# A change to a kernel

A Trainium2 kernel in raw Bass. Each change is traced through the code before it is run; then its result is given, and at the end why.

## The inputs

From the reference program:

~~~python
D_MODEL = 1024
BATCH = 1
SEQ = 256
DEPTH = 1
ATT_HEADS = 8
ATT_HEAD_DIM = 64
ATT_WIDTH = ATT_HEADS * ATT_HEAD_DIM
MOBA_BLOCK = 256
MOBA_TOPK = 3
MOBA_QBLOCK = 16
ROPE_THETA = 10000.0
HGRN_HEADS = 4
HGRN_KEY_DIM = 128
HGRN_VAL_DIM = 128
HGRN_FDIM = HGRN_HEADS * HGRN_KEY_DIM
HGRN_VDIM = HGRN_HEADS * HGRN_VAL_DIM
HGRN_CHUNK = 64
N_EXPERTS = 32
TOP_K = 4
D_EXPERT = 1024
SWIGLU_LIMIT = 7.0
SWIGLU_ALPHA = 1.702
MOE_BLOCK = 128
RMS_EPS = 1e-6
NEG = -1e30
IN_WIDTHS = [ATT_WIDTH, ATT_WIDTH, ATT_WIDTH,
             HGRN_FDIM, HGRN_FDIM, HGRN_VDIM, HGRN_VDIM,
             D_MODEL, D_MODEL]
D_IN = sum(IN_WIDTHS)
IN_SPLITS = list(np.cumsum(IN_WIDTHS)[:-1].tolist())
kernel_name = 'hybrid_moba_hgrn2_moe_block'
_drawn_inputs = setup_inputs
def setup_inputs(seed: int = 0) -> dict:
    key = jax.random.key(seed)
    ks = jax.random.split(key, 16)
    f32 = jnp.float32
    nrm = lambda k, shape, s: jax.random.normal(k, shape, f32) * s
    return {
        'x': jax.random.normal(ks[0], (BATCH, SEQ, D_MODEL), f32),
        'norm1_w': 1.0 + nrm(ks[1], (DEPTH, D_MODEL), 0.02),
        'w_in': nrm(ks[2], (DEPTH, D_MODEL, D_IN), D_MODEL ** -0.5),
        'moba_up': nrm(ks[3], (DEPTH, ATT_WIDTH, D_MODEL), ATT_WIDTH ** -0.5),
        'hgrn_lb_logits': nrm(ks[4], (DEPTH + 1, HGRN_FDIM), 0.1),
        'hgrn_norm_w': 1.0 + nrm(ks[5], (DEPTH, HGRN_VDIM), 0.02),
        'hgrn_up': nrm(ks[6], (DEPTH, HGRN_VDIM, D_MODEL), HGRN_VDIM ** -0.5),
        'w_out': nrm(ks[7], (DEPTH, D_MODEL, D_MODEL), D_MODEL ** -0.5),
        'norm2_w': 1.0 + nrm(ks[8], (DEPTH, D_MODEL), 0.02),
        'router_w': nrm(ks[9], (DEPTH, D_MODEL, N_EXPERTS), D_MODEL ** -0.5),
        'router_b': nrm(ks[10], (DEPTH, N_EXPERTS), 0.01),
        'w_gate_up': nrm(ks[11], (DEPTH, N_EXPERTS, D_MODEL, 2 * D_EXPERT), D_MODEL ** -0.5),
        'b_gate_up': nrm(ks[12], (DEPTH, N_EXPERTS, 2 * D_EXPERT), 0.01),
        'w_down': nrm(ks[13], (DEPTH, N_EXPERTS, D_EXPERT, D_MODEL), D_EXPERT ** -0.5),
        'b_down': nrm(ks[14], (DEPTH, N_EXPERTS, D_MODEL), 0.01),
        'final_norm_w': 1.0 + nrm(ks[15], (D_MODEL,), 0.02),
    }
def setup_inputs(seed=0):
    import zlib
    import numpy as np
    out = dict(_drawn_inputs(seed))
    spreads = {}
    factors = {'hgrn_lb_logits': 3.13,
     'hgrn_norm_w': 2.697,
     'b_gate_up': 8.0,
     'b_down': 8.0,
     'final_norm_w': 2.867}
    for name, (base, spread) in spreads.items():
        noise = np.random.default_rng([zlib.crc32(name.encode()), seed]).standard_normal(out[name].shape)
        drawn = base * np.exp(spread * noise) if base else spread * noise
        out[name] = __import__('jax').numpy.asarray(drawn.astype(out[name].dtype))
    for name, factor in factors.items():
        out[name] = (out[name] * factor).astype(out[name].dtype)
    return out
~~~

## The kernel

This version passes the check below. Parts that the changes do not touch are left out, as marked.

~~~python
import concourse.bass as bass
from concourse import mybir
from contextlib import ExitStack
F32 = mybir.dt.float32
F32R = mybir.dt.float32r
I32 = mybir.dt.int32
ALU = mybir.AluOpType
ACT = mybir.ActivationFunctionType
AX = mybir.AxisListType
P = 128
T = 256
TT = T // P
D = 1024
KD = D // P
HEADS, DH = 8, 64
GH, GK = 4, 128
CHUNK = 64
# ... lines 18 to 20 left out
ROUNDS = T // CAP
# ... lines 22 to 25 left out
BANKS = 8
# ... lines 27 to 30 left out
RING = 3
QA, KA, VA, QB, FB, IB, GB, GA0, GA1, GB0, GB1 = range(11)
LEVELS = [6, 5, 4, 3, 2, 1, 0]
NMASK = 7
DIAG = 6
# ... lines 36 to 48 stand in the diff
    n = AT_PIECE[what, j]
    who = PIECES[n][2]
    return who, sum(1 for p in PIECES[:n + 1] if p[2] == who)
def bank_units():
    u = [("rows", "dve")] + [(f"xT{tt}{j}", "act" if j else "dve") for tt in range(TT) for j in range(2)]
    u += [("f0", "act"), ("f1", "act"), ("q0", "dve"), ("q1", "dve")]
    u += [("qa0", "act"), ("D", "dve"), ("qa1", "act"), ("L6", "act"), ("X", "act")]
    u += [("ka0", "act"), ("L5", "dve"), ("ka1", "act"), ("L4", "dve"), ("va0", "act"), ("L3", "dve"), ("va1", "act")]
    u += [("L2", "dve"), ("ib0", "act"), ("L1", "dve"), ("ib1", "act"), ("L0", "dve"), ("g0", "act"), ("g1", "act")]
# ... lines 58 to 70 left out
UNITS = bank_units()
AT_UNIT = {name: n for n, (name, _) in enumerate(UNITS)}
# ... lines 73 to 76 left out
class Steps:
    def __init__(self, eng, own):
        self.eng, self.own, self.count, self.last = eng, own, {}, None
    def did(self, ins, sem=None, by=1):
        sem = self.own if sem is None else sem
        key = sem.name
        self.count[key] = self.count.get(key, 0) + by
        ins.then_inc(sem, by)
        self.last = (sem, self.count[key])
    def settle(self):
        self.eng.wait_ge(*self.last)
def hybrid_block(nc, A, out):
    ctx = ExitStack()
    with ctx:
        def sb(name, shape, dt=F32):
            return ctx.enter_context(nc.sbuf_tensor(name, shape, dt))
        def sem(name):
            return ctx.enter_context(nc.semaphore(name))
        with ExitStack() as early:
            def over(name, pages, dt=F32R):
                return early.enter_context(nc.sbuf_tensor(name, [P, 1024 * pages], dt))[:]
            hT_hi = over("hT_hi", 2).rearrange("p (k t) -> p k t", k=KD)
            mix_hi = over("mix_hi", 2)
# ... lines 100 to 113 stand in the diff
            later.enter_context(nc.sbuf_tensor("skip_m0", [P, 1024 * 7], F32))
            bias_parts = later.enter_context(nc.sbuf_tensor("bias_parts", [P, 1024], F32R))[:]
            later.enter_context(nc.sbuf_tensor("skip_m6", [P, 1024 + 768], F32))
# ... lines 117 to 119 left out
        S = sb("S", [P, 8, 4096])
        X = sb("X", [P, TT, D])
        CST = sb("CST", [P, 1152])
        MSK = sb("MSK", [P, NMASK, CHUNK], I32)
# ... lines 124 to 145 left out
        AT = page(14).rearrange("p (g f t) -> p g f t", g=2 * GH, f=2)
        CT = page(15)[:, 0:512].rearrange("p (h t) -> p h t", h=GH)
        gT, oT, sq, rms = page(9), page(12), page(13), page(8)
# ... lines 149 to 152 left out
        VI = mpage(2, 2).rearrange("p (a t n) -> p a t n", a=2, t=TT)
        va, ib = VI[:, 0], VI[:, 1]
        mixT = mpage(2, 2).rearrange("p (k t) -> p k t", k=KD)
        HT = mpage(4, 2).rearrange("p (k t) -> p k t", k=KD)
        HT1 = mpage(8, 2).rearrange("p (k t) -> p k t", k=KD)
# ... lines 158 to 202 left out
        def hi_part(where):
            buf, j = where
            if buf == "Q":
                return hi_a[:, 1024 * j:1024 * j + 1024].rearrange("p (k n) -> p k n", k=4)
            return {"A": hi_a, "B": hi_b, "C": hi_c}[buf][:, 2048 * j:2048 * j + 2048].rearrange("p (k n) -> p k n", k=KD)
        def raw_part(what, j, lo=False):
            s, kn = LOADS.index(what) % RING, 4 if what in ("mu", "hu") else KD
            whole = w_lo[s].rearrange("p (k n) -> p k n", k=kn) if lo else (wr4 if kn == 4 else wr8)[s]
            return whole[:, :, 256 * j:256 * j + 256]
        PS = [ctx.enter_context(nc.psum_tensor(f"PS{b}", [P, 512], F32)) for b in range(BANKS)]
# ... lines 213 to 215 left out
        def bank(name):
            return PS[AT_UNIT[name] % BANKS]
        x_loaded = [sem(f"x_loaded{tt}") for tt in range(TT)]
        small_loaded, lmask_loaded, n2w_loaded = sem("small_loaded"), sem("lmask_loaded"), sem("n2w_loaded")
        w_loaded = [sem(f"w_loaded{s}") for s in range(RING)]
        moe_small_loaded, bias_loaded, fw_loaded = sem("moe_small_loaded"), sem("bias_loaded"), sem("fw_loaded")
        bias_hi_ready, bias_ready = sem("bias_hi_ready"), sem("bias_ready")
# ... lines 223 to 229 stand in the diff
        lb_in_ready, lb_ready = sem("lb_in_ready"), sem("lb_ready")
        diff_ready, decay_ready, kq_ready, kx_ready, qk_ready = (
            sem(n) for n in ("diff_ready", "decay_ready", "kq_ready", "kx_ready", "qk_ready"))
        q_roped, k_roped = sem("q_roped"), sem("k_roped")
        dx_ready, dx_exp, mix_step = sem("dx_ready"), sem("dx_exp"), sem("mix_step")
        round_moved, fin_step = sem("round_moved"), sem("fin_step")
        smax_ready, exp_ready, prob_ready = sem("smax_ready"), sem("exp_ready"), sem("prob_ready")
        osq_ready, rms_ready, sig_ready, yb_ready, mix_ready = (
            sem(n) for n in ("osq_ready", "rms_ready", "sig_ready", "yb_ready", "mix_ready"))
# ... lines 239 to 244 left out
        ident_loaded = sem("ident_loaded")
        hi_ready, lo_ready = sem("hi_ready"), {"dve": sem("lo_ready_dve"), "pool": sem("lo_ready_pool")}
# ... lines 247 to 253 stand in the diff
        weights_used = sem("weights_used")
        selw_ready = sem("selw_ready")
# ... lines 256 to 262 left out
        def filled(eng, name):
            eng.wait_ge(bank_filled, AT_UNIT[name] + 1)
        def wait_drained(eng, name):
            who, n = drained(name)
            eng.wait_ge(drained_by[who], n)
        wi = A["w_in"].rearrange("l (k p) n -> p (l k) n", p=P)
        load_src = {"mu": A["moba_up"].rearrange("l (k p) n -> p (l k) n", p=P),
# ... lines 270 to 283 left out
        def slot_src(e, m):
            src = wgu[e + m // 4, m % 4] if m < 8 else wdn[e + (m - 8) // 2, m % 2]
            return src[0] if len(src.shape) == 3 else src
        def form_lo(eng, tensor_tensor, what, j):
            n = AT_PIECE[what, j]
            eng.wait_ge(hi_ready, n + 1)
            tensor_tensor(raw_part(what, j, lo=True), raw_part(what, j), hi_part(PIECES[n][3]),
                          ALU.subtract).then_inc(lo_ready[PIECES[n][2]], 1)
        block = ctx.enter_context(nc.Block())
        @block.sync
        def _(sp):
            for tt in range(TT):
                sp.dma_start(X[:, tt, :], A["x"][0, tt * P:(tt + 1) * P, :]).then_inc(x_loaded[tt], 16)
            sp.dma_start(CST[:, 0:128], A["cst"][:, 0:128]).then_inc(ident_loaded, 16)
            def load(e, j, m):
                slot = ring(j, m)[0]
                sp.dma_start(slots[slot], slot_src(e, m)).then_inc(slot_loaded[slot], 16)
            for n, what in enumerate(LOADS):
                if what == GB1:
                    load(0, 0, 9)
                if what == "mu":
                    filled(sp, "kT1")
                    load(0, 0, 0)
# ... lines 307 to 312 stand in the diff
                dst = wr4[s] if what in ("mu", "hu") else wr8[s]
                if n == 0:
                    sp.dma_start(dst[:, :, 0:256], load_src[what][:, :, 0:256]).then_inc(first_loaded, 16)
                    sp.dma_start(dst[:, :, 256:512], load_src[what][:, :, 256:512]).then_inc(w_loaded[s], 16)
                else:
                    sp.dma_start(dst, load_src[what]).then_inc(w_loaded[s], 16)
                if n == 1:
# ... lines 320 to 331 stand in the diff
            def used(p, m):
                if m >= 8 and m % 2:
                    sp.wait_ge(y_filled, p * 2 + (m - 8) // 2 + 1)
                elif m % 4 == 3:
                    sp.wait_ge(gu_filled, (p * 2 + m // 4) * 2 + 2)
                else:
                    sp.wait_ge(weights_used, p * 8 + (m - m // 4 if m < 8 else 6 + (m - 8) // 2) + 1)
            def load_pair(p, e, j, stop=12):
                for m in range(stop):
                    used(p + (m - SLOTS) // 12, (m - SLOTS) % 12)
                    load(e, j, m)
            for m in (10, 11):
                used(0, m - SLOTS)
                load(0, 0, m)
            with sp.Fori(0, 2) as c:
# ... lines 347 to 357 left out
            sp.wait_ge(rounds_ready, 1)
# ... lines 359 to 372 left out
            for n, (tt, half) in enumerate(((0, 0), (0, 1), (1, 0))):
                c = slice(512 * half, 512 * half + 512)
                sp.wait_ge(out_ready, n + 1)
                sp.dma_start(out[0, tt * P:(tt + 1) * P, c], XN[:, tt, c]).then_inc(out_stored, 16)
            sp.wait_ge(out_stored, 16 * 2 * TT)
        @block.gpsimd
        def _(pool):
# ... lines 380 to 382 left out
            nc.gpsimd.memset(reset.rearrange("p (c t) -> p c t", t=CHUNK)[:, :, 0:1], 0.0).then_inc(pool_ready, 1)
            nc.gpsimd.memset(page(14), 0.0).then_inc(pool_ready, 1)
            pool.wait_ge(cst_loaded, 16)
            for raw, units, done in ((qraw, "qa", q_roped), (kraw, "ka", k_roped)):
                for tt in range(TT):
# ... lines 388 to 394 left out
                    for f in range(2):
                        nc.gpsimd.tensor_tensor(t1[:, :, f, :], r4[:, :, f, :], cs, ALU.mult)
                        ins = nc.gpsimd.tensor_tensor(t2[:, :, f, :], r4[:, :, 1 - f, :], sn, ALU.mult)
                    st.did(ins)
# ... lines 399 to 404 stand in the diff
            for r0, n, name in ((0, 8, "norm1_w"), (8, 8, "hgrn_lb_logits"), (16, 4, "hgrn_norm_w")):
                se.dma_start(ROWS[r0:r0 + n, :], A[name].rearrange("a (r c) -> (a r) c", c=P)).then_inc(small_loaded, 16)
            with nc.allow_non_contiguous_dma(reason="8-byte pieces, once"):
                se.dma_start(n2w.rearrange("p (s k) -> p s k", k=2),
                             A["norm2_w"].rearrange("l (s p k) -> p (l s) k", p=P, k=2)).then_inc(n2w_loaded, 16)
            def root(dst, src, scale):
                return nc.scalar.activation(dst, src, ACT.Sqrt, bias=eps, scale=scale)
# ... lines 412 to 420 left out
            def copy_out(name, dst, src=None):
                filled(se, name)
                st.did(nc.scalar.copy(dst, bank(name)[:] if src is None else src), drained_by["act"])
            def round_hi(what, j):
                n = AT_PIECE[what, j]
                if PIECES[n][4]:
                    filled(se, PIECES[n][4])
                m = LOADS.index(what)
                se.wait_ge(w_loaded[m % RING], 16 * (m // RING + 1))
                st.did(nc.scalar.copy(hi_part(PIECES[n][3]), raw_part(what, j)), hi_ready)
            wait_drained(se, "rows")
            for tt in range(TT):
                filled(se, f"xT{tt}1")
                for a in range(4):
                    ins = nc.scalar.activation(HT1[:, 4 + a, P * tt:P * tt + P], bank(f"xT{tt}1")[:, P * a:P * a + P],
                                               ACT.Copy, scale=n1w[:, 4 + a:5 + a])
                st.did(ins, drained_by["act"])
            wait_drained(se, "xT10")
# ... lines 439 to 460 stand in the diff
                d4 = DD[n % 2].rearrange("p (b f t) -> p b f t", f=2, t=h)
                late = bcum.rearrange("p (b f t) -> p b f t", f=2, t=h) if lv == 6 else d4
# ... lines 463 to 466 left out
            bl = h3(bcum)[:, :, CHUNK - 1:T:CHUNK]
# ... lines 468 to 472 left out
            nc.scalar.activation(dx[:, :, CHUNK:2 * CHUNK], dx[:, :, CHUNK:2 * CHUNK], ACT.Exp)
            st.did(nc.scalar.activation(dx[:, :, 2 * CHUNK:3 * CHUNK], h3(bcum)[:, :, 2 * CHUNK:3 * CHUNK], ACT.Exp), dx_exp)
# ... lines 475 to 477 left out
            for j in range(2):
                round_hi(VA, j)
            se.wait_ge(pool_ready, 2)
            copy_out("L6", AT[0:CHUNK, :, 1, :], bank("L6")[0:CHUNK, :].rearrange("p (g t) -> p g t", t=CHUNK))
            copy_out("X", CT.rearrange("p h t -> p (h t)"))
# ... lines 483 to 486 left out
            for j in range(2):
                round_hi(IB, j)
# ... lines 489 to 491 left out
            copy_out("va1", va[:, 1, :])
            for j in range(2):
# ... lines 494 to 499 stand in the diff
                name, dst, j = gates[n]
                copy_out(name, dst[:, 512 * j:512 * j + 512])
# ... lines 502 to 511 left out
            def probs_out(h):
                copy_out(f"pT{h}", PT[:, h, :], bank(f"pT{h}")[:, 0:384])
# ... lines 514 to 517 left out
            for j in range(2):
                filled(se, f"o{j}")
                nc.scalar.activation(sq[:, 512 * j:512 * j + 512], bank(f"o{j}")[:], ACT.Square).then_inc(osq_ready, 1)
                st.did(nc.scalar.copy(oT[:, 512 * j:512 * j + 512], bank(f"o{j}")[:]), drained_by["act"])
# ... lines 522 to 534 left out
            round_hi(*GATES[9][1:])
            for j in range(2):
                filled(se, f"ms{j}")
                st.did(root(rms[:, 512 * j:512 * j + 512], bank(f"ms{j}")[:], 1.0 / GK), drained_by["act"])
            probs_out(6)
            probs_out(7)
            for dst, src in ((RW.rearrange("p (s k) e -> p s (k e)", k=2),
                              A["router_w"].rearrange("l (s p k) e -> p (l s) (k e)", p=P, k=2)),
                             (RB, A["router_b"].to_broadcast([P, E]))):
                se.dma_start(dst, src).then_inc(router_loaded, 16)
            st.did(nc.scalar.activation(sq[:], gT[:], ACT.Sigmoid), sig_ready)
            st.did(nc.scalar.activation(gaT[:], gaT[:], ACT.Sigmoid), sig_ready)
            gate_out(8)
            for j in range(2):
                round_hi("mu", j)
            for j in range(2):
# ... lines 551 to 565 stand in the diff
                if j == 3:
                    round_hi("wo1", 1)
                se.wait_ge(mix_step, j + 1)
                st.did(nc.scalar.copy(mix_hi[:, 2 * j:2 * j + 2, :], mixT[:, 2 * j:2 * j + 2, :]), mix_hi_ready)
            se.wait_ge(mix_ready, 1)
            b_gu = A["b_gate_up"][0].rearrange("e (g n) -> g e n", g=2)
            for x in range(4):
                se.dma_start(bias_raw[E * x:E * x + E, :], b_gu[x % 2]).then_inc(bias_loaded, 16)
            for n in range(2):
                for tt in range(TT):
                    c = slice(512 * n, 512 * n + 512)
# ... lines 577 to 589 left out
            nc.scalar.copy(nm4, nm4).then_inc(y_ready, 1)
            wait_drained(se, "rt")
            se.dma_start(FW, A["final_norm_w"].unsqueeze(0).to_broadcast([P, D])).then_inc(fw_loaded, 16)
# ... lines 593 to 596 left out
            se.dma_start(DN_B, A["b_down"][0]).then_inc(moe_small_loaded, 16)
# ... lines 598 to 602 left out
            def drain_y(i, b):
# ... lines 604 to 606 left out
                nc.scalar.copy(Y[rows, 512:1024], multi[64:128, :]).then_inc(y_ready, 1)
            def pair(p, last=False):
                expert(p * 2, 0)
                se.wait_ge(selT_filled, p + 1)
                nc.scalar.copy(selT, gath[:, 0:T]).then_inc(selT_drained, 1)
                expert(p * 2 + 1, 1)
                drain_y(p * 2, 0)
                if last:
                    se.wait_ge(y_filled, p * 2 + 2)
                    nc.scalar.copy(Y[64:128, 0:512], multi[0:64, :]).then_inc(y_ready, 1)
# ... lines 617 to 650 left out
        def _(ve):
# ... lines 652 to 663 left out
            drain("rows", v.tensor_copy(COLS[:, 0:20], bank("rows")[:, 0:20]))
# ... lines 665 to 673 left out
            def weighted_T(name, tt, j, w, dst):
                filled(ve, name)
                drain(name, v.tensor_tensor(dst[:, 4 * j:4 * j + 4, P * tt:P * tt + P],
                                            bank(name)[:].rearrange("p (k t) -> p k t", k=4),
                                            w[:, 4 * j:4 * j + 4].unsqueeze(2).to_broadcast([P, 4, P]), ALU.mult))
            for tt in range(TT):
                weighted_T(f"xT{tt}0", tt, 0, n1w, HT1)
            def lo(what, j):
                form_lo(ve, v.tensor_tensor, what, j)
            ve.wait_ge(hT_hi_ready, 1)
            st.did(v.tensor_tensor(hT_lo, HT1, hT_hi, ALU.subtract), hT_lo_ready)
            ve.wait_ge(lb_ready, 1)
            st.did(v.tensor_scalar(lbm, lbd, 1.0, None, ALU.add))
            st.settle()
            st.did(v.reciprocal(lb, lbm))
            st.settle()
# ... lines 690 to 705 stand in the diff
                drain(f"q{j}", v.tensor_tensor(qs[:, c], bank(f"q{j}")[:], sgq[:, c], ALU.mult))
            st.settle()
            ve.wait_ge(logf_ready, 1)
            ve.wait_ge(pool_ready, 1)
            st.did(v.tensor_tensor_scan(bcum[:], reset, logf[:], 0.0, ALU.mult, ALU.add), dec_in_ready)
# ... lines 711 to 738 left out
            def cross_differences():
                b3, dx = h3(bcum), h3(KX)
                C = CHUNK
                st.did(v.tensor_tensor(dx[:, :, C:2 * C], b3[:, :, 2 * C - 1:2 * C].to_broadcast([P, GH, C]),
                                       b3[:, :, C:2 * C], ALU.subtract), dx_ready)
            def cross_factors():
                kx, kq, k3, q3 = (h3(a) for a in (KX, KQ[0], kf, qs))
                dx = h3(KX)
                C = CHUNK
                ve.wait_ge(dx_exp, 1)
                v.tensor_tensor(kx[:, :, C:2 * C], k3[:, :, C:2 * C], dx[:, :, C:2 * C], ALU.mult)
                v.tensor_tensor(kx[:, :, 2 * C:3 * C], q3[:, :, 2 * C:3 * C], dx[:, :, 2 * C:3 * C], ALU.mult)
                ve.wait_ge(dec_ready, 1)
                v.tensor_tensor(kx[:, :, 0:C], kq[:, :, 0:C], dec[:, 0:4].unsqueeze(2).to_broadcast([P, GH, C]), ALU.mult)
                st.did(v.tensor_tensor(kx[:, :, 3 * C:4 * C], kq[:, :, 3 * C:4 * C],
                                       dec[:, 4:8].unsqueeze(2).to_broadcast([P, GH, C]), ALU.mult), kx_ready)
            def take_level(name, m):
                filled(ve, name)
                drain(name, v.copy_predicated(AT[:, :, 0, :], MSK[:, m, :].unsqueeze(1).to_broadcast([P, 8, CHUNK]),
                                              bank(name)[:].rearrange("p (g t) -> p g t", t=CHUNK)))
# ... lines 759 to 761 left out
            differences(1)
            lo(KA, 0)
# ... lines 764 to 770 stand in the diff
            differences(2)
            st.settle()
            cross_factors()
# ... lines 774 to 779 stand in the diff
            for n in range(1, len(LEVELS)):
                if n + 2 < len(LEVELS):
# ... lines 782 to 785 left out
                if n == 2:
                    for j in range(2):
                        lo(IB, j)
                if n == 4:
                    for j in range(2):
                        lo(GB, j)
            def softmax_max(h):
# ... lines 793 to 796 left out
                drain(f"sc{h}", v.tensor_tensor(s, bank(f"sc{h}")[:, 0:384], amask, ALU.add))
# ... lines 798 to 812 left out
            for h in range(0, HEADS, 2):
# ... lines 814 to 817 left out
                lo(*GATES[5 + h // 2][1:])
            lo(*GATES[9][1:])
            for j in range(2):
                wait_drained(ve, f"ms{j}")
                c = slice(512 * j, 512 * j + 512)
                st.did(v.reciprocal(rms[:, c], rms[:, c]))
            ve.wait_ge(dve_step, st.count[dve_step.name])
            for h in range(GH):
                c = slice(T * h, T * h + T)
                st.did(v.scalar_tensor_tensor(out=oT[:, c], in0=oT[:, c], scalar=hnw[:, h:h + 1], in1=rms[:, c],
                                              op0=ALU.mult, op1=ALU.mult))
# ... lines 829 to 842 stand in the diff
            ve.wait_ge(sig_ready, 2)
            for j in range(4):
                c = slice(512 * j, 512 * j + 512)
                filled(ve, f"mu{j}")
                drain(f"mu{j}", v.tensor_tensor(flat[:, c], bank(f"mu{j}")[:], gaT[:, c], ALU.mult))
                if j == 0:
                    ve.wait_ge(o_hi_ready, 1)
                    st.did(v.tensor_tensor(o_lo.rearrange("p k t -> p (k t)"), oT, o_hi.rearrange("p k t -> p (k t)"),
                                           ALU.subtract), yb_ready)
                lo("hu", j)
            for j in range(4):
                c = slice(512 * j, 512 * j + 512)
                ve.wait_ge(sig_ready, 3)
                filled(ve, f"hu{j}")
# ... lines 857 to 862 stand in the diff
                name = f"wo{tt}{n}"
                filled(ve, name)
                xs = X[:, tt, 512 * n:512 * n + 512]
                drain(name, v.tensor_tensor(xs, bank(name)[:], xs, ALU.add))
                st.settle()
                st.did(v.tensor_copy(SMALL[:, 610:611], eps), res_ready)
            def normalise(tt):
# ... lines 870 to 872 left out
                for n in range(2):
                    c = slice(512 * n, 512 * n + 512)
                    st.did(v.tensor_scalar(XN[:, tt, c].rearrange("p (s k q) -> p s k q", s=2, k=2),
                                           X[:, tt, c].rearrange("p (s q k) -> p s k q", s=2, k=2),
                                           rstd[:, tt:tt + 1], None, ALU.mult), xn2_ready)
# ... lines 878 to 889 stand in the diff
            ve.wait_ge(n2w_loaded, 16)
            weighted_T("h2T00", 0, 0, n2w, HT)
# ... lines 892 to 899 left out
            drain("rt", v.tensor_tensor(lg, bank("rt")[:, 0:64].rearrange("p (t e) -> p t e", t=TT),
# ... lines 901 to 933 left out
            drain("pos", v.scalar_tensor_tensor(out=posm, in0=pp, scalar=1.0, in1=mask, op0=ALU.add, op1=ALU.mult))
# ... lines 935 to 950 left out
            def drain_gathered(p):
                for part, src in enumerate((gath, multi if isinstance(p, int) and p == 0 else gu[0])):
                    ve.wait_ge(gath_filled, p * 2 + part + 1)
                    v.tensor_tensor(hTe[:, 4 * part:4 * part + 4, :], src[:].rearrange("p (k s) -> p k s", k=4),
                                    n2w[:, 4 * part:4 * part + 4].unsqueeze(2).to_broadcast([P, 4, P]),
                                    ALU.mult).then_inc(hTe_ready, 1)
            def activate(i, half):
# ... lines 958 to 963 left out
                v.scalar_tensor_tensor(out=up[:, c], in0=up[:, c], scalar=1.0, in1=gate[:, c],
                                       op0=ALU.add, op1=ALU.mult).then_inc(up_ready, 1)
                ve.wait_ge(up_ready, i * 2 + half + 1)
                ve.wait_ge(sigm_ready, i * 2 + half + 1)
                v.tensor_tensor(act.rearrange("p (c q) -> p q c", c=4)[:, 64 * half:64 * half + 64, :],
                                up[:, c].rearrange("p (q c) -> p q c", c=4), sg[:, c].rearrange("p (q c) -> p q c", c=4),
                                ALU.mult).then_inc(act_ready, 1)
# ... lines 971 to 989 left out
            drain("all", v.reduce_max(CM, bank("all")[:, 0:E], AX.X))
# ... lines 991 to 993 left out
            drain("wT", v.tensor_copy(wT, bank("wT")[0:E, 0:T]))
# ... lines 995 to 1039 left out
        def _(pe):
            mm, tr = nc.tensor.matmul, nc.tensor.transpose
            n_unit = [0]
            def begin(name):
                assert UNITS[n_unit[0]][0] == name, (name, UNITS[n_unit[0]])
                if n_unit[0] >= BANKS:
                    wait_drained(pe, UNITS[n_unit[0] - BANKS][0])
                return bank(name)
            def end(ins):
                ins.then_inc(bank_filled, 1)
                n_unit[0] += 1
            def weights(what, name):
                n = LOADS.index(what)
                if name == "f0":
                    pe.wait_ge(first_loaded, 16)
# ... lines 1055 to 1074 stand in the diff
                    k = 4 * j + a
                    ins = tr(ps[:, P * a:P * a + P], XN[:, tt, P * k:P * k + P], ident)
                end(ins)
            pe.wait_ge(ident_loaded, 16)
            pe.wait_ge(small_loaded, 48)
            end(tr(begin("rows")[:, 0:20], ROWS[0:20, :], ident[0:20, 0:20]))
            for tt in range(TT):
# ... lines 1082 to 1090 stand in the diff
            def split_T(name, what, j, hi=hT_hi, lo=hT_lo, lo_there=(hT_lo_ready, 1), kn=KD):
                ps = begin(name)
                n = AT_PIECE[what, j]
                w_h, w_l = hi_part(PIECES[n][3]), raw_part(what, j, lo=True)
                pe.wait_ge(hi_ready, n + 1)
                for a in range(2):
                    for w, x in ((w_h, hi), (w_l, hi), (w_h, lo)):
                        if a == 0 and w is w_l:
                            wait_lo(what, j)
                        if a == 0 and x is lo:
                            pe.wait_ge(*lo_there)
                        for k in range(kn):
                            ins = mm(ps[:, T * a:T * a + T], w[:, k, P * a:P * a + P], x[:, k, :],
                                     start=(k == 0 and w is w_h and x is hi), stop=(k == kn - 1 and x is lo))
                end(ins)
# ... lines 1106 to 1112 stand in the diff
                for k in range(KD):
                    mm(ps[:].rearrange("p (j n) -> p j n", j=2), hi[:, k, rows], w_h[:, k], start=(k == 0), stop=False)
                wait_lo(what, 1)
                for k in range(KD):
                    mm(ps[:], hi[:, k, rows], w_l[:, k, :], start=False, stop=False)
                pe.wait_ge(*lo_there)
                for k in range(KD):
                    ins = mm(ps[:].rearrange("p (j n) -> p j n", j=2), lo[:, k, rows], w_h[:, k], start=False,
                             stop=(k == KD - 1))
                end(ins)
            split_T("f1", FB, 1)
            for j in range(2):
                split_T(f"q{j}", QB, j)
            def level(name):
# ... lines 1127 to 1137 left out
                C = CHUNK
# ... lines 1139 to 1161 left out
            def scores(h):
                both = begin(f"sc{h}"), bank(f"sc{h + 1}")
                if AT_UNIT[f"sc{h + 1}"] >= BANKS:
                    wait_drained(pe, UNITS[AT_UNIT[f"sc{h + 1}"] - BANKS][0])
                for c, q, k in ((0, 0, 0), (128, 1, 1), (256, 1, 0)):
                    for f, ps in enumerate(both):
                        r = slice(64 * f, 64 * f + 64)
                        ins = mm(ps[:, c:c + P], qT[r, h // 2, P * q:P * q + P], kT[r, h // 2, P * k:P * k + P],
                                 start=True, stop=True)
                        if c == 256:
                            if f:
                                assert begin(f"sc{h + 1}") is not None
                            end(ins)
            def probs_T(h):
                ps = begin(f"pT{h}")
                pe.wait_ge(prob_ready, h + 1)
                for a in range(3):
                    ins = tr(ps[:, P * a:P * a + P], SM[:, h % 4, P * a:P * a + P], ident)
# ... lines 1180 to 1199 stand in the diff
            split("qa1", QA, 1)
            level("L6")
            level("X")
            split("ka0", KA, 0)
            level("L5")
            split("ka1", KA, 1)
            level("L4")
            split("va0", VA, 0)
            level("L3")
            split("va1", VA, 1)
            level("L2")
            split("ib0", IB, 0)
            level("L1")
            split("ib1", IB, 1)
            level("L0")
# ... lines 1215 to 1222 stand in the diff
            turned(qraw, "qT")
            split_T(*GATES[2])
            pe.wait_ge(k_roped, TT)
# ... lines 1226 to 1234 left out
            for j in range(2):
                ps = begin(f"ms{j}")
                pe.wait_ge(osq_ready, j + 1)
                end(mm(ps[:], ones, sq[:, 512 * j:512 * j + 512], start=True, stop=True))
# ... lines 1239 to 1242 left out
            for j in range(2):
                ps = begin(f"ya{j}")
                for a in range(2):
                    for q, k, c in ((0, 0, 0), (1, 1, 128), (1, 0, 256)):
                        for f in range(2):
                            h = 4 * j + 2 * a + f
                            ins = mm(ps[64 * f:64 * f + 64, T * a + P * q:T * a + P * q + P],
                                     va[:, k, 64 * h:64 * h + 64], PT[:, h, c:c + P], start=(c < 256), stop=(c != 128))
                end(ins)
            split_T(*GATES[9])
            wait_drained(pe, "ya1")
            for j in range(4):
                split_T(f"mu{j}", "mu", j, ya_hi, ya_lo, (ya_lo_ready, 2), kn=4)
# ... lines 1256 to 1264 stand in the diff
            transposed("h2T00", 0, 0)
            transposed("h2T01", 0, 1)
            def keep_clock(n, free_bank):
                for _ in range(n):
                    mm(free_bank[:], ident, CST[:, 0:512], start=True, stop=True)
            def logits_T(tt):
                ps = begin(f"rt{tt}")
                pe.wait_ge(router_loaded, 32)
                for k in range(KD):
                    if k % 4 == 0:
                        wait_drained(pe, f"h2T{tt}{k // 4}")
                    ins = mm(ps[0:E, 0:P], RW[:, k, :], HT[:, k, P * tt:P * tt + P], start=(k == 0), stop=(k == KD - 1))
                end(ins)
            logits_T(0)
            keep_clock(1, bank("h2T10"))
# ... lines 1280 to 1322 left out
            def gate_up(at, i, m, b, opening):
# ... lines 1324 to 1330 left out
                for s in range(4):
# ... lines 1332 to 1334 left out
                    if s < 3:
# ... lines 1336 to 1341 left out
                        if s == 2:
                            if opening:
                                pe.wait_ge(bias_ready, 1)
                            for half in range(2):
                                mm(gu[half][:], pick[:, b].rearrange("p g s -> p (g s)"),
                                   bias_parts[:, 512 * half:512 * half + 512], start=False, stop=False,
                                   skip_group_check=True)
# ... lines 1349 to 1382 left out
            def add_residual():
                for tt in range(TT):
                    for n in range(2):
                        mm(acc[tt][n][:], ident, X[:, tt, 512 * n:512 * n + 512], start=False, stop=True,
                           skip_group_check=True)
# ... lines 1388 to 1490 left out
~~~

## The check

Each version is built for the chip and then run in the instruction-level simulator with its race detector on. The run must end, and the outputs must be finite and agree with the reference within bounds. A version can fail by a data race, a semaphore race, a deadlock, NaN or inf, wrong values, a read of memory that it has not written, or a refusal by the build. The simulator fills memory that was never written with NaN and refuses most reads of bytes that still belong to an earlier tile.

## Change 1, to the kernel above

~~~diff
--- before.py
+++ after.py
@@ -36,13 +36,14 @@
 LOADS = [FB, QB, QA, KA, VA, IB, GB, GA0, GA1, GB0, GB1, "mu", "hu", "wo0", "wo1"]
 GATES = [("g0", GB, 0), ("g1", GB, 1)] + [(f"ga{j}", GA0 + j // 2, j % 2) for j in range(4)] + \
     [(f"gb{j}", GB0 + j // 2, j % 2) for j in range(4)]
-PIECES = [(FB, 1, "dve", ("C", 0), None), (QB, 0, "dve", ("C", 1), None)] + \
-    [(QA, j, "dve", ("A", j), None) for j in range(2)] + [(QB, 1, "dve", ("C", 0), "f1")] + \
-    [(KA, j, "dve", ("B", j), None) for j in range(2)] + [(VA, j, "dve", ("A", j), "qa1") for j in range(2)] + \
+PIECES = [(FB, 1, "dve", ("C", 0), None), (QB, 0, "dve", ("C", 1), None), (QB, 1, "dve", ("B", 1), "f0")] + \
+    [(QA, j, "dve", ("A", j), None) for j in range(2)] + \
+    [(KA, j, "dve", ("B", j), "q1" if j else "f0") for j in range(2)] + [(VA, j, "dve", ("A", j), "qa1") for j in range(2)] + \
     [(IB, j, "dve", ("B", j), "ka1") for j in range(2)] + \
     [(what, j, "dve", ("A", j % 2), "va1" if n < 2 else GATES[n - 2][0]) for n, (_, what, j) in enumerate(GATES)] + \
     [("mu", j, "dve", ("Q", j), f"gb{2 + j // 2}") for j in range(4)] + \
     [("hu", j, "dve", ("Q", j), f"mu{j}") for j in range(4)] + \
+    [("wo0", j, "dve", ("C", j), None) for j in range(2)] + \
     [("wo1", j, "dve", ("A", j), f"hu{2 * j + 1}") for j in range(2)]
 AT_PIECE = {(p[0], p[1]): n for n, p in enumerate(PIECES)}
 def lo_done(what, j):
@@ -100,14 +101,15 @@
             ya_hi, ya_lo = (mix_hi[:, 1024 * n:1024 * n + 1024].rearrange("p (k t) -> p k t", k=4) for n in range(2))
             mix_hi = mix_hi.rearrange("p (k t) -> p k t", k=KD)
             mix_lo = over("mix_lo", 2).rearrange("p (k t) -> p k t", k=KD)
-            hT_lo = over("hT_lo", 2).rearrange("p (k t) -> p k t", k=KD)
+            hT_lo = over("hT_lo", 2)
+            o_hi, o_lo = (hT_lo[:, 1024 * n:1024 * n + 1024].rearrange("p (k t) -> p k t", k=4) for n in range(2))
+            hT_lo = hT_lo.rearrange("p (k t) -> p k t", k=KD)
             over("skip_m6e", 2, F32)
             hi_b = over("hi_b", 4)
             over("skip_m12", 1, F32)
-            over("skip_s0", 10, F32)
+            over("skip_s0", 8, F32)
             hi_c = over("hi_c", 4)
-            o_lo, o_hi = (hi_c[:, 1024 * n:1024 * n + 1024].rearrange("p (k t) -> p k t", k=4) for n in range(2))
-            over("skip_s14", 2, F32)
+            over("skip_s12", 4, F32)
             hi_a = over("hi_a", 4)
             w_lo = [over(f"w_lo{s}", 4) for s in range(RING)]
         with ExitStack() as later:
@@ -223,7 +225,7 @@
         bank_filled = sem("bank_filled")
         drained_by = {"act": sem("drained_by_act"), "dve": sem("drained_by_dve")}
         act_step, dve_step, pool_step = sem("act_step"), sem("dve_step"), sem("pool_step")
-        pool_ready = sem("pool_ready")
+        pool_ready, at_moved, at_ready = sem("pool_ready"), sem("at_moved"), sem("at_ready")
         eps_ready, root_ready, xn_ready = sem("eps_ready"), sem("root_ready"), sem("xn_ready")
         f_ready, logf_ready, sgq_ready = sem("f_ready"), sem("logf_ready"), sem("sgq_ready")
         dec_in_ready, dec_ready = sem("dec_in_ready"), sem("dec_ready")
@@ -247,7 +249,6 @@
         hT_hi_ready, hT_lo_ready = sem("hT_hi_ready"), sem("hT_lo_ready")
         mix_hi_ready, mix_lo_ready = sem("mix_hi_ready"), sem("mix_lo_ready")
         ya_lo_ready, o_ready, o_hi_ready = sem("ya_lo_ready"), sem("o_ready"), sem("o_hi_ready")
-        o_upper, hT_ready = sem("o_upper"), sem("hT_ready")
         first_loaded, cst_loaded, router_loaded = sem("first_loaded"), sem("cst_loaded"), sem("router_loaded")
         slot_loaded = [sem(f"slot_loaded{s}") for s in range(SLOTS)]
         last_loaded = sem("last_loaded")
@@ -307,6 +308,9 @@
                 if what == "wo0":
                     filled(sp, "ya1")
                     load(0, 0, 1)
+                if what == "wo1":
+                    sp.wait_ge(yb_ready, 1)
+                    load(0, 0, 3)
                 if n >= RING:
                     filled(sp, last_unit[LOADS[n - RING]])
                 s = n % RING
@@ -320,12 +324,12 @@
                     sp.dma_start(CST[:, 128:], A["cst"][:, 128:]).then_inc(cst_loaded, 16)
                     sp.dma_start(MSK[:], A["lmask"].rearrange("p (m t) -> p m t", t=CHUNK)).then_inc(lmask_loaded, 16)
             filled(sp, "hu3")
-            for m in (2, 3, 5):
-                load(0, 0, m)
+            load(0, 0, 5)
             sp.wait_ge(mix_ready, 1)
             load(0, 0, 8)
             filled(sp, "wo10")
-            load(0, 0, 6)
+            for m in (2, 6):
+                load(0, 0, m)
             filled(sp, "wo11")
             for m in (4, 7):
                 load(0, 0, m)
@@ -399,6 +403,9 @@
                     st.settle()
                     nc.gpsimd.tensor_tensor(r4[:, :, 0, :], t1[:, :, 0, :], t2[:, :, 0, :], ALU.subtract)
                     st.did(nc.gpsimd.tensor_tensor(r4[:, :, 1, :], t1[:, :, 1, :], t2[:, :, 1, :], ALU.add), done)
+            pool.wait_ge(k_roped, TT)
+            pool.wait_ge(at_moved, 1)
+            nc.gpsimd.memset(AT[CHUNK:P, :, 0, :], 0.0).then_inc(at_ready, 1)
         @block.scalar
         def _(se):
             st = Steps(se, act_step)
@@ -439,22 +446,20 @@
             wait_drained(se, "xT11")
             st.did(nc.scalar.copy(hT_hi, HT1), hT_hi_ready)
             round_hi(FB, 1)
-            round_hi(QB, 0)
+            for j in range(2):
+                round_hi(QB, j)
             filled(se, "f0")
             st.did(nc.scalar.activation(kf[:, 0:512], bank("f0")[:], ACT.Sigmoid), drained_by["act"])
-            for j in range(2):
-                round_hi(QA, j)
+            round_hi(QA, 0)
             filled(se, "f1")
             st.did(nc.scalar.activation(kf[:, 512:1024], bank("f1")[:], ACT.Sigmoid), drained_by["act"])
-            round_hi(QB, 1)
+            round_hi(QA, 1)
             se.wait_ge(f_ready, 1)
             st.did(nc.scalar.activation(logf[:], bcum[:], ACT.Ln), logf_ready)
             for j in range(2):
                 filled(se, f"q{j}")
                 st.did(nc.scalar.activation(sgq[:, 512 * j:512 * j + 512], bank(f"q{j}")[:], ACT.Sigmoid), sgq_ready)
-                if j == 0:
-                    for i in range(2):
-                        round_hi(KA, i)
+                round_hi(KA, j)
             def decays(n):
                 lv = LEVELS[n]
                 h = 1 << lv
@@ -494,6 +499,8 @@
                 round_hi(GB, j)
             copy_out("ib0", ib[:, 0, :])
             copy_out("ib1", ib[:, 1, :])
+            wait_drained(se, "L0")
+            st.did(nc.scalar.copy(AT[CHUNK:P, :, 1, :], AT[CHUNK:P, :, 0, :]), at_moved)
             gates = [("g0", gT, 0), ("g1", gT, 1)] + [(f"ga{j}", gaT, j) for j in range(4)] + \
                 [(f"gb{j}", gbT, j) for j in range(4)]
             def gate_out(n):
@@ -551,15 +558,18 @@
                 filled(se, f"ya{j}")
                 st.did(nc.scalar.copy(ya_hi[:, 2 * j:2 * j + 2, :].rearrange("p a t -> p (a t)"), bank(f"ya{j}")[:]),
                        drained_by["act"])
+            gate_out(9)
+            st.settle()
+            for j in range(2, 4):
+                round_hi("mu", j)
             se.wait_ge(o_ready, 1)
             st.did(nc.scalar.copy(o_hi.rearrange("p k t -> p (k t)"), oT), o_hi_ready)
-            gate_out(9)
-            st.settle()
-            for j in range(2, 4):
-                round_hi("mu", j)
+            round_hi("hu", 0)
             st.did(nc.scalar.activation(gbT[:], gbT[:], ACT.Sigmoid), sig_ready)
-            for j in range(4):
+            for j in range(1, 4):
                 round_hi("hu", j)
+            for j in range(2):
+                round_hi("wo0", j)
             round_hi("wo1", 0)
             filled(se, "mu3")
             for j in range(4):
@@ -690,16 +700,16 @@
             st.did(v.tensor_scalar(oml, lb, -1.0, 1.0, ALU.mult, ALU.add))
             st.settle()
             lo(FB, 1)
-            lo(QB, 0)
-            for j in range(2):
-                lo(QA, j)
+            for j in range(2):
+                lo(QB, j)
             wait_drained(ve, "f1")
             for h in range(GH):
                 c = slice(T * h, T * h + T)
                 st.did(v.tensor_scalar(bcum[:, c], kf[:, c], oml[:, h:h + 1], lb[:, h:h + 1], ALU.mult, ALU.add), f_ready if h == GH - 1 else None)
             st.settle()
             st.did(v.tensor_scalar(kf[:], bcum[:], -1.0, 1.0, ALU.mult, ALU.add))
-            lo(QB, 1)
+            for j in range(2):
+                lo(QA, j)
             def silu(j):
                 ve.wait_ge(sgq_ready, j + 1)
                 c = slice(512 * j, 512 * j + 512)
@@ -764,7 +774,6 @@
             silu(1)
             ve.wait_ge(drained_by["dve"], st.count[drained_by["dve"].name])
             st.did(v.tensor_scalar(SMALL[:, 608:609], eps, 1.0, None, ALU.mult), qk_ready)
-            lo(KA, 1)
             cross_differences()
             factors(0)
             factors(1)
@@ -774,6 +783,7 @@
             ve.wait_ge(lmask_loaded, 16)
             ve.wait_ge(pool_ready, 2)
             take_level("D", DIAG)
+            lo(KA, 1)
             factors(2)
             for j in range(2):
                 lo(VA, j)
@@ -829,14 +839,14 @@
             ve.wait_ge(sig_ready, 1)
             st.did(v.tensor_tensor(sq[:], sq[:], gT[:], ALU.mult))
             st.settle()
-            st.did(v.tensor_tensor(oT[:], oT[:], sq[:], ALU.mult), o_ready)
-            for j in range(2):
-                lo("mu", j)
+            lo("mu", 0)
             wait_drained(ve, "ya1")
             for j in range(2):
                 st.did(v.tensor_tensor(ya_lo[:, 2 * j:2 * j + 2, :].rearrange("p a t -> p (a t)"), bank(f"ya{j}")[:],
                                        ya_hi[:, 2 * j:2 * j + 2, :].rearrange("p a t -> p (a t)"), ALU.subtract),
                        ya_lo_ready)
+            lo("mu", 1)
+            st.did(v.tensor_tensor(oT[:], oT[:], sq[:], ALU.mult), o_ready)
             for j in range(2, 4):
                 lo("mu", j)
             flat = mixT.rearrange("p k t -> p (k t)")
@@ -857,6 +867,8 @@
                 drain(f"hu{j}", v.tensor_tensor(gbT[:, c], bank(f"hu{j}")[:], gbT[:, c], ALU.mult))
                 st.settle()
                 st.did(v.tensor_tensor(flat[:, c], flat[:, c], gbT[:, c], ALU.add), mix_step)
+                if j < 2:
+                    lo("wo0", j)
             st.settle()
             st.did(v.tensor_scalar(SMALL[:, 609:610], eps, 1.0, None, ALU.mult), mix_ready)
             def residual(tt, n):
@@ -878,12 +890,12 @@
             def drain_logits(tt):
                 filled(ve, f"rt{tt}")
                 drain(f"rt{tt}", v.tensor_copy(lgT[:, P * tt:P * tt + P], bank(f"rt{tt}")[0:E, 0:P]))
+            ve.wait_ge(mix_hi_ready, 4)
+            st.did(v.tensor_tensor(mix_lo, mixT, mix_hi, ALU.subtract), mix_lo_ready)
             lo("wo1", 0)
             lo("wo1", 1)
             residual(0, 0)
             residual(1, 0)
-            ve.wait_ge(mix_hi_ready, 4)
-            st.did(v.tensor_tensor(mix_lo, mixT, mix_hi, ALU.subtract), mix_lo_ready)
             residual(0, 1)
             normalise(0)
             residual(1, 1)
@@ -1055,20 +1067,6 @@
                 else:
                     pe.wait_ge(w_loaded[n % RING], 16 * (n // RING + 1))
                 return wr4[n % RING] if what in ("mu", "hu") else wr8[n % RING]
-            def proj_T(name, what, j, src, kn=KD):
-                ps, w = begin(name), weights(what, name)
-                for a in range(2):
-                    for k in range(kn):
-                        c = P * (2 * j + a)
-                        ins = mm(ps[:, T * a:T * a + T], w[:, k, c:c + P], src[:, k, :], start=(k == 0), stop=(k == kn - 1))
-                end(ins)
-            def proj(name, what, tt, src):
-                ps, w = begin(name), weights(what, name)
-                for k in range(KD):
-                    if name == "wo00" and k % 2 == 0:
-                        pe.wait_ge(mix_step, k // 2 + 1)
-                    ins = mm(ps[:], src[:, k, P * tt:P * tt + P], w[:, k, :], start=(k == 0), stop=(k == KD - 1))
-                end(ins)
             def transposed(name, tt, j):
                 ps = begin(name)
                 for a in range(4):
@@ -1082,9 +1080,15 @@
                 pe.wait_ge(xn_ready, tt + 1)
                 for j in range(2):
                     transposed(f"xT{tt}{j}", tt, j)
-            wait_drained(pe, "xT10")
-            wait_drained(pe, "xT11")
-            proj_T("f0", FB, 0, HT1)
+            ps, w = begin("f0"), weights(FB, "f0")
+            for tt in range(TT):
+                for j in range(2):
+                    wait_drained(pe, f"xT{tt}{j}")
+                for a in range(2):
+                    for k in range(KD):
+                        ins = mm(ps[:, T * a + P * tt:T * a + P * tt + P], w[:, k, P * a:P * a + P],
+                                 HT1[:, k, P * tt:P * tt + P], start=(k == 0), stop=(k == KD - 1))
+            end(ins)
             def wait_lo(what, j):
                 who, n = lo_done(what, j)
                 pe.wait_ge(lo_ready[who], n)
@@ -1106,7 +1110,7 @@
             def split(name, what, tt, hi=hT_hi, lo=hT_lo, lo_there=(hT_lo_ready, 1)):
                 ps = begin(name)
                 n, s = AT_PIECE[what, 1], LOADS.index(what) % RING
-                w_h = (hi_a if PIECES[n][3][0] == "A" else hi_b).rearrange("p (j k n) -> p k j n", j=2, k=KD)
+                w_h = {"A": hi_a, "B": hi_b, "C": hi_c}[PIECES[n][3][0]].rearrange("p (j k n) -> p k j n", j=2, k=KD)
                 w_l = w_lo[s].rearrange("p (k n) -> p k n", k=KD)
                 rows = slice(P * tt, P * tt + P)
                 pe.wait_ge(hi_ready, n + 1)
@@ -1180,20 +1184,13 @@
                 end(ins)
             def recurrent_out(j):
                 ps = begin(f"o{j}")
-                heads = [(T * a, 2 * j + a, slice(P * (2 * j + a), P * (2 * j + a) + P)) for a in range(2)]
-                for o, h, c in heads:
+                for a in range(2):
+                    h, o = 2 * j + a, T * a
+                    c = slice(P * h, P * h + P)
                     for b in range(2):
-                        mm(ps[:, o + P * b:o + P * b + P], ib[0:CHUNK, b, c],
-                           AT[0:CHUNK, GH * b + h].rearrange("p f t -> p (f t)"), start=(o == 0 and b == 0), stop=True,
-                           skip_group_check=True)
-                for o, h, c in heads:
-                    ins = mm(ps[:, o + P:o + T], ib[:, 0, c], CT[:, h, :], start=False, stop=True, skip_group_check=True)
-                ins.then_inc(o_upper, 1)
-                pe.wait_ge(o_upper, j + 1)
-                for o, h, c in heads:
-                    for b in range(2):
-                        ins = mm(ps[:, o + P * b + CHUNK:o + P * b + P], ib[CHUNK:P, b, c],
-                                 AT[CHUNK:P, GH * b + h, 0, :], start=False, stop=True, skip_group_check=True)
+                        ins = mm(ps[:, o + P * b:o + P * b + P], ib[:, b, c],
+                                 AT[:, GH * b + h].rearrange("p f t -> p (f t)"), start=True, stop=(b == 0))
+                    ins = mm(ps[:, o + P:o + T], ib[:, 0, c], CT[:, h, :], start=False, stop=True)
                 end(ins)
             split("qa0", QA, 0)
             level("D")
@@ -1215,8 +1212,8 @@
             split_T(*GATES[0])
             split_T(*GATES[1])
             wait_drained(pe, "ib1")
-            wait_drained(pe, "L0")
             wait_drained(pe, "X")
+            pe.wait_ge(at_ready, 1)
             recurrent_out(0)
             recurrent_out(1)
             pe.wait_ge(q_roped, TT)
@@ -1256,9 +1253,39 @@
             pe.wait_ge(o_hi_ready, 1)
             for j in range(4):
                 split_T(f"hu{j}", "hu", j, o_hi, o_lo, (yb_ready, 1), kn=4)
-            for name in ("wo00", "wo10"):
-                proj(name, "wo0", int(name[2]), src=mixT)
-            pe.wait_ge(mix_hi_ready, 4)
+            def mixed():
+                ps = [begin("wo00"), bank("wo10")]
+                wait_drained(pe, UNITS[AT_UNIT["wo10"] - BANKS][0])
+                n, s = AT_PIECE["wo0", 1], LOADS.index("wo0") % RING
+                w_h = hi_c.rearrange("p (j k n) -> p k j n", j=2, k=KD)
+                w_l = w_lo[s].rearrange("p (k n) -> p k n", k=KD)
+                def high(tt, ks):
+                    for k in ks:
+                        mm(ps[tt][:].rearrange("p (j n) -> p j n", j=2), mix_hi[:, k, P * tt:P * tt + P], w_h[:, k],
+                           start=(k == 0), stop=False)
+                def rest(tt, ks):
+                    for k in ks:
+                        mm(ps[tt][:], mix_hi[:, k, P * tt:P * tt + P], w_l[:, k, :], start=False, stop=False)
+                pe.wait_ge(hi_ready, n + 1)
+                pe.wait_ge(mix_hi_ready, 3)
+                high(0, range(6))
+                high(1, range(6))
+                wait_lo("wo0", 1)
+                rest(0, range(6))
+                rest(1, range(6))
+                pe.wait_ge(mix_hi_ready, 4)
+                for tt in range(TT):
+                    high(tt, (6, 7))
+                    rest(tt, (6, 7))
+                pe.wait_ge(mix_lo_ready, 1)
+                for tt in range(TT):
+                    if tt:
+                        assert begin("wo10") is not None
+                    for k in range(KD):
+                        ins = mm(ps[tt][:].rearrange("p (j n) -> p j n", j=2), mix_lo[:, k, P * tt:P * tt + P], w_h[:, k],
+                                 start=False, stop=(k == KD - 1))
+                    end(ins)
+            mixed()
             for name in ("wo01", "wo11"):
                 split(name, "wo1", int(name[2]), mix_hi, mix_lo, (mix_lo_ready, 1))
             pe.wait_ge(xn2_ready, 2)
~~~

### Trace

1. Hunks in order.
 - `PIECES`: QB1 goes to ("B", 1) waiting on f0, KA gains waits, wo0 gets two pieces in "C".
 - Layout: `o_hi`/`o_lo` move into `hT_lo`; `hi_c` moves from S pages 10-13 to 8-11.
 - Semaphores: `at_moved` and `at_ready` added, `o_upper` and `hT_ready` dropped.
 - Sync queue: slot 3 loads before wo1, slot 2 after wo10.
 - GpSimd: a zero of `AT[CHUNK:P, :, 0, :]`.
 - ScalarE: QB1 rounded earlier, an AT copy, `gate_out(9)` before `o_hi`, wo0 rounding.
 - VectorE: QB, QA, KA1 and mu `lo` calls reordered, wo0 `lo`, `mix_lo` earlier.
 - PE: f0 by token half, `split` takes "C", new `recurrent_out`, `mixed()`.

2. Do the counted semaphores `hi_ready` and `lo_ready` still follow `PIECES`? The list is FB1, QB0, QB1, QA0, QA1, KA0, KA1, VA, IB, gates, mu0-3, hu0-3, wo0 0-1, wo1 0-1. ScalarE rounds FB1, QB0, QB1, QA0, QA1, KA0 after q0, KA1 after q1, and later mu2, mu3, hu0, hu1-3, wo0, wo1 0, wo1 1. VectorE runs FB1, QB0, QB1, then QA, KA0, KA1 after `take_level("D", DIAG)`, VA, IB, gates, mu0, mu1, mu2-3, hu in the mu loop, wo0 after hu0 and hu1, then wo1. Both match.

3. Early buffers. `HT1 = mpage(8, 2)`. Counting from `skip_m6e` at m6, `hi_b` is m8-11, so QB1 lies in m10-11, beside HT1. KA0 overwrites HT1 only after q0 is filled; that unit waited for `hT_lo_ready`, VectorE's read of HT1, and follows f0, PE's reader of HT1. KA1 overwrites QB1 after `"q1"`. FB1 now lies in pages 8-9 and QB0 in 10-11. `rms` and `gT` occupy 8 and 9 only later; the other early residents of 8-9 are in left-out lines, so that question stays unseen.

4. Can the early order lock up? ScalarE's QB1 waits for f0, which needs only raw weights and the HT1 drains. PE's f1 needs FB1 hi and lo, both issued before any wait on f1. KA0 needs its load, which follows f1. KA1's `lo` after D is safe: D, qa1, L6 and X precede ka0 on PE, and none of them uses KA. ka0 does need `lo(KA, 1)`, which VectorE issues right after draining D. No cycle appears.

5. f0: for tt 0 PE waits for xT00 and xT01, then runs a = 0 and a = 1, each k 0..7 with `start=(k == 0)`. The columns are 0-127 and 256-383; tt 1 fills 128-255 and 384-511. The Trainium skill, on PSUM, says a first matmul clears the bits of the whole bank but no data. Each group has ended before the next one starts, so no sum is lost. HT1 columns still being written for tt 1 are disjoint from those read.

6. `recurrent_out`: old upper partitions of `AT[..., 0, :]` fed columns from `CHUNK` on. Now ScalarE copies them to f = 1 and GpSimd zeroes f = 0, so one K = 128 product gives the same sum. For b = 1, `start=True, stop=False` is followed at once by the CT product with `start=False, stop=True` on the same 128 columns. The next head's start clears only bits of finished groups.

7. AT ordering: `wait_drained(se, "L0")`, copy with `at_moved`, `pool.wait_ge(at_moved, 1)`, memset with `at_ready`, `pe.wait_ge(at_ready, 1)`. The chain carries L0 to PE although its direct wait is gone; L6's copy precedes X's drain on ScalarE, and PE waits for X. GpSimd touches SBUF only. Could it cycle? `k_roped` needs ka1, which precedes L0 on PE. L0's VectorE drain needs `lo(GB, j)`, whose rounding ScalarE does before its L0 wait. None.

8. `o_hi` and `o_lo` in `hT_lo`: its last matmul reader is gb3. `gate_out(9)` waits for gb3 filled and now precedes the `o_hi` copy, so the overwrite is ordered; `o_lo` follows `o_hi_ready`. HT shares m4-5 but is written after the residual units, past hu3.

9. The mu stretch: VectorE forms mu0, waits for ya1's drain, forms `ya_lo`, mu1, then oT. ScalarE rounds mu0 and mu1 before copying `ya_hi`, so VectorE is fed; then gate_out(9), mu2-3, and only then `o_ready`. gb3 on PE needs `lo(*GATES[9][1:])`, already issued. hu0's rounding waits for mu0, which needs mu0 pieces and `ya_lo_ready` 2 and not `sig_ready` 3. `sig_ready` 3 comes after it, before the hu loop needs it.

10. Slot loads. Slot 3 is pages 12-15: oT, sq, AT, CT. `yb_ready` comes with the last oT read, after `o_hi_ready`, whose producer waited for `o_ready`, the last sq read. PE's AT and CT reads ended before o0/o1 were drained. Could gaT or gbT live there? Their pages are in left-out lines. Slot 2 (8-11) loads after wo10, the last `hi_c` reader. Slot 5 is `w_lo[0]`, last used by hu; slot 6 is `w_lo[1]`, used by wo0, index 13 mod 3 = 1, and also waits for wo10.

11. wo0 hi in pages 8-11: rms and gT are last read by VectorE before `o_ready`, and ScalarE waited for that. The wo0 raw and lo use ring slot 1, freed by gb3. VectorE's `lo("wo0", 0)` after hu0 waits for ScalarE's rounding, which needs only mu3 filled and the loads; mu3 precedes hu0 on PE.

12. `mixed()`: two banks, each started once at k = 0. `mix_hi_ready` 3 covers k 0-5, then 4 covers 6-7. Per bank: eight high, eight low-weight, eight `mix_lo` products, stop on the last. `wait_drained` guards wo10's bank before writing. `begin`/`end` keep the order wo00, wo10. `mix_lo` lies on mixT (m2-3): it waits `mix_hi_ready` 4, past every ScalarE read, and the old PE read of mixT through `proj` is gone. ScalarE's wo1 1 waits for hu3, not for wo0, so `mix_hi` 4 arrives. `lo("wo1", ...)` before `residual(0, 0)` needs only ScalarE.

13. Weighing: no ordered pair failed and no wait lacks its increment. The remaining doubt is pages 8-9 and m10-11 early, and unseen uses of the dropped semaphores. The riskiest new access is the slot 3 DMA over oT and sq, closed by `sp.wait_ge(yb_ready, 1)`. The forecast is a pass.

Verdict before the run: it passes the check (chance of passing: 82 in 100).

### Result

The version passed the check. It also gave the right result on a Trainium2 chip.

## Why change 1 passed

A near version failed with a data race:

~~~text
RaceCondition: Serialization hazard (Pool instruction with Q7 core 4 writing SBUF partitions 64-79 then Pool instruction with Q7 core 0 writing SBUF partitions 64-79): the earlier instruction is Pool instruction #32 and engine Pool is only synchronized with Pool instructions through #30 when the current instruction issues; two Q7 cores both reading, or both writing, the same 16 SBUF partitions at the same time can corrupt data and hang the Pool engine (seen on trn2 hardware). Make the Pool engine wait for the earlier instruction's completion before it issues the current one.
Earlier instruction:
[cut]
~~~

From that version to this one:

~~~diff
--- before.py
+++ after.py
@@ -404,4 +404,5 @@
                     nc.gpsimd.tensor_tensor(r4[:, :, 0, :], t1[:, :, 0, :], t2[:, :, 0, :], ALU.subtract)
                     st.did(nc.gpsimd.tensor_tensor(r4[:, :, 1, :], t1[:, :, 1, :], t2[:, :, 1, :], ALU.add), done)
+            pool.wait_ge(k_roped, TT)
             pool.wait_ge(at_moved, 1)
             nc.gpsimd.memset(AT[CHUNK:P, :, 0, :], 0.0).then_inc(at_ready, 1)
~~~

The new zeroing of `AT[CHUNK:P, :, 0, :]` is the easiest place to break. It runs on GpSimd right after the RoPE loop and starts at partition 64, so its Q7 cores count from there: core 0 writes partitions 64-79. A Pool instruction starting at partition 0 gives those partitions to core 4. The message states the rule: two Q7 cores both writing, or both reading, the same 16 partitions at once can corrupt data and hang the Pool engine. The Trainium skill adds, on the GPSIMD engine, that consecutive Pool instructions are no barrier between the cores.

The last RoPE subtract and add are followed by no `st.settle()`. The near version had only `pool.wait_ge(at_moved, 1)`, whose chain through L0, VectorE and ScalarE does not wait for the rotated K; PE waits for `k_roped` only after `recurrent_out`. Its run reports Pool synchronised through #30 while #32 wrote with core 4. Instruction #32 is likely the final RoPE add and the later one the memset.

`pool.wait_ge(k_roped, TT)` makes Pool wait for both increments carried by the two K adds. The line is in the passing version, which passed the simulator and gave the right result on the chip.

The trace in hindsight. The forecast was right, but the decisive protection was never credited. Step 7 covered the AT chain and asked of `k_roped` just whether it could cycle; it did not ask whether the memset could overlap the RoPE writes on other Q7 cores. Step 13 named the slot 3 DMA as the riskiest access instead.



Step 10's page range for slot 3 and its use of `w_lo` for slots 5 and 6 rested on a slot table that is left out. The pass leaves no observed fault from the doubts about pages 8-9, m10-11 and the dropped semaphores, though the run does not prove each ordering separately.

To carry over. When a GpSimd instruction with a new start partition is added after other Pool work, map both instructions' Q7 cores onto 16-partition blocks and find the Pool wait for the earlier one's completion; a wait on another engine's chain helps only if that chain includes it.
